# A change to a kernel

A Trainium2 kernel in raw Bass. Each change is traced through the code before it is run; then its result is given, and at the end why.

## The inputs

From the reference program:

~~~python
D_MODEL = 1024
BATCH = 1
SEQ = 512
DEPTH = 2
CHUNK = 64
Q_BLOCK = 128
MIX_WIDTH = D_MODEL
FOX_HEADS = 8
FOX_HEAD_DIM = 64
FOX_WIDTH = FOX_HEADS * FOX_HEAD_DIM
RET_HEADS = 4
RET_HEAD_DIM = 128
RET_WIDTH = RET_HEADS * RET_HEAD_DIM
IN_WIDTH = 3 * FOX_WIDTH + FOX_HEADS + 4 * RET_WIDTH
ROPE_BASE = 10000.0
N_GROUPS = 4
EXPERTS_PER_GROUP = 8
N_EXPERTS = N_GROUPS * EXPERTS_PER_GROUP
TOP_K_INNER = 2
D_EXPERT = D_MODEL // 2
DISPATCH_BLOCK = 128
RMS_EPS = 1e-6
kernel_name = 'hybrid_fox_retnet_hmoe_trunk'
_drawn_inputs = setup_inputs
def setup_inputs(seed: int = 0) -> dict:
    key = jax.random.key(seed)
    ks = jax.random.split(key, 14)
    f32 = jnp.float32
    def nrm(k, shape, scale):
        return jax.random.normal(k, shape, f32) * scale
    return {
        'x': nrm(ks[0], (BATCH, SEQ, D_MODEL), 1.0),
        'norm_mix_w': 1.0 + nrm(ks[1], (DEPTH, D_MODEL), 0.1),
        'w_in': nrm(ks[2], (DEPTH, D_MODEL, IN_WIDTH), D_MODEL ** -0.5),
        'fox_forget_b': jax.random.uniform(ks[3], (DEPTH, FOX_HEADS), f32, 1.0, 3.0),
        'w_out': nrm(ks[4], (DEPTH, MIX_WIDTH, D_MODEL), MIX_WIDTH ** -0.5),
        'norm_ffn_w': 1.0 + nrm(ks[5], (DEPTH, D_MODEL), 0.1),
        'w_router_group': nrm(ks[6], (DEPTH, D_MODEL, N_GROUPS), D_MODEL ** -0.5),
        'b_router_group': nrm(ks[7], (DEPTH, N_GROUPS), 0.01),
        'w_router_expert': nrm(ks[8], (DEPTH, D_MODEL, N_EXPERTS), D_MODEL ** -0.5),
        'b_router_expert': nrm(ks[9], (DEPTH, N_EXPERTS), 0.01),
        'w_expert_gate': nrm(ks[10], (DEPTH, N_EXPERTS, D_MODEL, D_EXPERT), D_MODEL ** -0.5),
        'w_expert_up': nrm(ks[11], (DEPTH, N_EXPERTS, D_MODEL, D_EXPERT), D_MODEL ** -0.5),
        'w_expert_down': nrm(ks[12], (DEPTH, N_EXPERTS, D_EXPERT, D_MODEL), D_EXPERT ** -0.5),
        'norm_final_w': 1.0 + nrm(ks[13], (D_MODEL,), 0.1),
    }
def setup_inputs(seed=0):
    import zlib
    import numpy as np
    out = dict(_drawn_inputs(seed))
    spreads = {}
    factors = {'b_router_group': 3.272}
    for name, (base, spread) in spreads.items():
        noise = np.random.default_rng([zlib.crc32(name.encode()), seed]).standard_normal(out[name].shape)
        drawn = base * np.exp(spread * noise) if base else spread * noise
        out[name] = __import__('jax').numpy.asarray(drawn.astype(out[name].dtype))
    for name, factor in factors.items():
        out[name] = (out[name] * factor).astype(out[name].dtype)
    return out
~~~

## The kernel

This version passes the check below. Parts that the changes do not touch are left out, as marked.

~~~python
import numpy as np
import concourse.bass as bass
from concourse import mybir
from contextlib import ExitStack
F32 = mybir.dt.float32
F32R = mybir.dt.float32r
I16 = mybir.dt.int16
I32 = mybir.dt.int32
ALU = mybir.AluOpType
ACT = mybir.ActivationFunctionType
AX = mybir.AxisListType
P = 128
DEPTH, T, D = 2, 512, 1024
NT = T // P
KC = D // P
FH, FD = 8, 64
RH, RD = 4, 128
CHUNK = 64
NG, EPG, TOPK = 4, 8, 2
NE = NG * EPG
DE = D // 2
EPS = 1e-6
ROPE_BASE = 10000.0
NEG = -3.0e38
SLOTS = 64
N_SMALL = 6 * DEPTH + 2 * (DEPTH - 1)
MAXBLK = T // SLOTS
NOV = max(k for k in range(NE * MAXBLK)
          if min(k, NE) * (SLOTS + 1) + max(k - NE, 0) * SLOTS <= T * TOPK)
NMORE = NOV + NOV % 2
NCOL = NE + NMORE
EMPTY = 2 * T
assert T & (T - 1) == 0
EXPERT = 2 * KC * DE + (DE // P) * D
RING = 3
TAIL = NE % RING or RING
SLAB = KC * P
# ... lines 38 to 45 left out
RAW, CUT = 2, 3
WR0 = 2 * EXPERT
WS0 = WR0 + RAW * SLAB
FP = FH // 2
# ... lines 50 to 54 left out
PLEN = P * NT * (NT + 1) // 2
# ... lines 56 to 60 left out
AREA = CS0 + 2 * T
# ... lines 62 to 75 left out
def pblk(qb):
    return P * qb * (qb + 1) // 2
def tblk(j):
    return sum(T - P * i for i in range(j))
def const_layout():
    parts = [("ident", P), ("mask", P), ("ones", P), ("lower", P), ("slot", P),
             ("g", NG), ("o", EPG), ("over", MAXBLK - 1), ("step", MAXBLK - 1), ("blk", NMORE),
             ("row", TOPK * NT), ("off", 1), ("eps", 1), ("one", 1), ("head", FH)]
    at, out = 0, {}
    for name, n in parts:
        out[name] = (at, at + n)
        at += n
    return out, at
CONST, NCONST = const_layout()
# ... lines 90 to 92 left out
    def put(name, v):
        c[:, CONST[name][0]:CONST[name][1]] = v
# ... lines 95 to 110 left out
    half = RD // 2
# ... lines 112 to 123 left out
KINDS = ("fq", "fk", "fv", "rq", "rk", "rv", "rg")
FF_COL = 3 * FH * FD
UNITS = ([("ff",)] + [(kind, i) for kind in ("fv", "rv") for i in range(4)]
         + [(kind, i) for i in range(4) for kind in ("fq", "fk")]
         + [(kind, i) for kind in ("rq", "rk", "rg") for i in range(4)])
COLUMN = {("ff",): FF_COL}
COLUMN.update({(kind, i): 512 * n + (0 if kind in ("fv", "rv") else P * i) + (FH if n >= 3 else 0)
               for n, kind in enumerate(KINDS) for i in range(4)})
NU = len(UNITS)
# ... lines 133 to 145 left out
    last = [("PT", FH - 2), ("PT", FH - 1)]
# ... lines 147 to 173 left out
STEPS = steps()
# ... lines 175 to 225 left out
WHERE, USES = banks()
def trunk_kernel(nc, x, norm_mix_w, w_in, fox_forget_b, w_out, norm_ffn_w, w_router_group, b_router_group,
                 w_router_expert, b_router_expert, w_expert_gate, w_expert_up, w_expert_down, norm_final_w,
                 const, rope, decay, number, out):
    with ExitStack() as ctx:
        def sb(name, shape, dt=F32):
            return ctx.enter_context(nc.sbuf_tensor(name, shape, dt))
        def sem(name):
            return ctx.enter_context(nc.semaphore(name))
        rows_dram = nc.dram_tensor("rows", [2 * T, 512], F32, kind="Internal").ap()
        area = sb("area", [P, AREA])
        area_base = nc.sbuf_base - 4 * AREA
        xres = sb("xres", [P, NT, D])
# ... lines 239 to 243 left out
        nfe = sb("nfe", [P, DEPTH, KC])
        fgb = sb("fgb", [FH, DEPTH])
        stat = sb("stat", [P, 32])
# ... lines 247 to 256 left out
        def k(name):
            return kst[:, CONST[name][0]:CONST[name][1]]
        def at(start, n, parts=P):
            return area[0:parts, start:start + n]
        def split(name, start, shape):
            return nc.alloc_sbuf_tensor_at(name, [P, *shape], F32R, offset=area_base + 4 * start)
# ... lines 263 to 288 left out
        wexp = [(at(s * EXPERT, 2 * KC * DE).rearrange("p (g c n) -> p g c n", g=2, c=KC),
                 at(s * EXPERT + 2 * KC * DE, (DE // P) * D).rearrange("p (c n) -> p c n", n=D))
                for s in range(RING)]
# ... lines 292 to 300 left out
        def rt(*shape):
            n = int(np.prod(shape))
            v = at(free[0], n)
            free[0] += n
            if len(shape) == 1:
                return v
            names = "abcd"[:len(shape)]
            return v.rearrange(f"p ({' '.join(names)}) -> p {' '.join(names)}",
                               **{c: s for c, s in zip(names, shape)})
        def rt_one_pass(name, *shape):
            start = -(-free[0] // 8) * 8
            free[0] = start + int(np.prod(shape))
            return split(name, start, list(shape))
# ... lines 314 to 342 left out
        bank = [ctx.enter_context(nc.psum_tensor(f"bank{i}", [P, 512], F32)) for i in range(8)]
        full = [sem(f"bank{i}_full") for i in range(8)]
        freed = [sem(f"bank{i}_free") for i in range(8)]
        s_const, s_small = sem("const_loaded"), sem("small_loaded")
        s_first = sem("first_layer_small_loaded")
        s_x = [sem(f"x{t}_loaded") for t in range(NT)]
        s_slab = [sem(f"slab{i}_loaded") for i in range(RAW)]
        s_whi, s_wlo = sem("slab_hi_ready"), sem("slab_lo_ready")
        s_hhi = sem("input_hi_ready")
        s_wo = [sem(f"w_out{i}_loaded") for i in range(2)]
        s_woh, s_wol = sem("w_out_hi_ready"), sem("w_out_lo_ready")
        s_mh, s_ml = sem("mixed_hi_ready"), sem("mixed_lo_ready")
# ... lines 355 to 380 left out
        s_xn2 = sem("ffn_xn_ready")
        s_rows = [sem(f"rows{i}_saved") for i in range(2)]
        s_rtw = sem("router_weights_scaled")
        s_sums = sem("sums_rounded")
        s_rin = sem("router_exp_asked")
        s_rexp = sem("router_exp_done")
        s_hot = sem("choices_ready")
        s_tabin = sem("one_hots_of_experts_ready")
        s_hots = sem("one_hots_of_slots_ready")
        s_tab = sem("tables_ready")
        s_wtin, s_wt = sem("slot_weight_one_hots_ready"), sem("slot_weights_ready")
        s_xgz = sem("gathered_rows_cleared")
        s_morein = sem("more_one_hots_ready")
        s_more = sem("further_tables_ready")
        s_wb = sem("ffn_weight_spread")
        s_w = [[sem(f"slot{s}_{n}_loaded") for n in ("gate_up_a", "gate_up_b", "down")] for s in range(RING)]
        s_gi = sem("gathers_issued")
        s_gat = [sem(f"rows_gathered{i}") for i in range(3)]
        s_xtf, s_xt = sem("block_transposed"), sem("block_input_ready")
        s_gh = sem("gate_up_half_done")
        s_gu, s_sg, s_h = sem("gate_up_done"), sem("silu_done"), sem("hidden_ready")
        s_hxf, s_hx = sem("hidden_transposed"), sem("hidden_t_ready")
        s_yf = sem("down_done")
        s_yh, s_yl = sem("block_output_hi_ready"), sem("block_output_lo_ready")
        s_oh = sem("slot_one_hot_ready")
        s_sf = [sem(f"spread{i}_done") for i in range(4)]
        s_sa = [sem(f"spread{i}_added") for i in range(4)]
        s_passed = sem("gpsimd_waits_passed")
        s_act = sem("scalar_chain")
        s_dve = sem("vector_chain")
        s_fw = sem("final_weight_loaded")
        s_fin_a, s_fin = sem("first_final_rows_ready"), sem("further_final_rows_ready")
        s_fxw = sem("first_final_rows_weighted")
        s_out = sem("out_stored")
        ov = [{n: sem(f"further{l}_{n}") for n in (
            "idx", "gathered", "weights", "xt_full", "xt", "gate_up", "silu", "hidden", "hx_full", "hx",
            "down", "onehot", "out_hi", "out_lo", "spread", "half_added", "added_half", "added")} for l in range(DEPTH)]
        def result(name, layer):
            b, n = WHERE[name]
            return b, layer * USES[b] + n + 1
        def is_full(eng, name, layer):
            b, n = result(name, layer)
            eng.wait_ge(full[b], n)
        def is_taken(eng, name, layer):
            b, n = result(name, layer)
            eng.wait_ge(freed[b], 2 * n)
        def may_fill(eng, name, layer):
            b, n = result(name, layer)
            if not isinstance(n, int) or n > 1:
                eng.wait_ge(freed[b], 2 * (n - 1))
        def spread_use(layer, e, t):
            return 2 * (layer * NE + e) + t // 2 + 1
        block = ctx.enter_context(nc.Block())
        @block.sync
        def _(sp):
            for t in range(NT):
                sp.dma_start(xres[:, t, :], x[0, t * P:(t + 1) * P, :]).then_inc(s_x[t], 16)
                if t == 0:
                    sp.dma_start(kst[:, :], const).then_inc(s_const, 16)
                if t == NT - 1:
                    sp.dma_start(tokn[:, :], number).then_inc(s_const, 16)
            def load_slab(layer, n):
# ... lines 443 to 446 left out
                if UNITS[n][0] in ("fv", "rv"):
                    r = 2 * P * UNITS[n][1]
                    sp.dma_start(slab[g % RAW].rearrange("p c n -> p (c n)").rearrange("p (c n) -> p c n", c=2),
                                 w_in[layer, r:r + 2 * P, c:c + 512].rearrange("(c p) n -> p c n", p=P)
                                 ).then_inc(s_slab[g % RAW], 16)
                else:
                    sp.dma_start(slab[g % RAW], w_in[layer, :, c:c + P].rearrange("(c p) n -> p c n", p=P)
                                 ).then_inc(s_slab[g % RAW], 16)
            def load_norms(l):
                if l:
                    sp.dma_start(nmw[:, l, :], norm_mix_w[l].rearrange("(c p) -> p c", p=P),
                                 allow_slow_non_contiguous=True).then_inc(s_small, 16)
                    sp.dma_start(fgb[:, l:l + 1], fox_forget_b[l].rearrange("(h a) -> h a", a=1)
                                 ).then_inc(s_small, 16)
                sp.dma_start(nfw[:, l, :], norm_ffn_w[l].rearrange("(c p) -> p c", p=P),
                             allow_slow_non_contiguous=True).then_inc(s_small, 16)
                sp.dma_start(nfe[:, l, :].rearrange("p (h j) -> p h j", h=2),
                             norm_ffn_w[l].rearrange("(h p j) -> p h j", h=2, j=4)).then_inc(s_small, 16)
            def load_router(l):
                sp.dma_start(rtw[:, l, :, 0:NG], w_router_group[l].rearrange("(c p) n -> p c n", p=P)
                             ).then_inc(s_small, 16)
                sp.dma_start(rtw[:, l, :, NG:], w_router_expert[l].rearrange("(c p) n -> p c n", p=P)
                             ).then_inc(s_small, 16)
                sp.dma_start(rtb[:, l, 0:NG], b_router_group[l:l + 1, :].broadcast_to([P, NG])
                             ).then_inc(s_small, 16)
                sp.dma_start(rtb[:, l, NG:], b_router_expert[l:l + 1, :].broadcast_to([P, NE])
                             ).then_inc(s_small, 16)
            def down_rows(layer, e):
                return w_expert_down[layer, bass.ds(e, 1), :, :].rearrange("a (b p j) n -> p (a b) (j n)", b=2, p=P)
            def load_rows(layer, e, slot, half, i):
                c0, c1 = KC // 2 * half, KC // 2 * (half + 1)
                weight = (w_expert_gate, w_expert_up)[i]
                sp.dma_start(wexp[slot][0][:, i, c0:c1, :].rearrange("p c n -> p (c n)"),
                             weight[layer, bass.ds(e, 1), P * c0:P * c1, :]
                             .rearrange("a (p c) n -> p (a c n)", p=P)).then_inc(s_w[slot][half], 16)
            def load_gate_up(layer, e, slot):
                for half in range(2):
                    for i in range(2):
                        load_rows(layer, e, slot, half, i)
            def load_down(layer, e, slot):
                sp.dma_start(wexp[slot][1].rearrange("p (b j) n -> p b (j n)", b=2), down_rows(layer, e)
                             ).then_inc(s_w[slot][2], 16)
            for layer in range(DEPTH):
                if layer == 0:
                    for n in range(RAW):
                        load_slab(layer, n)
                if layer > 0:
                    sp.wait_ge(s_yf, layer * NE)
                    sp.dma_start(at(DK0, T), decay[:, 0:T]).then_inc(s_decay, 16)
                    for i in range(4):
                        sp.wait_ge(s_sf[i], spread_use(layer - 1, NE - 1, NT - 1))
                    sp.dma_start(at(CS0, 2 * T), rope).then_inc(s_rope, 16)
                for n in range(RAW, NU):
                    load_slab(layer, n)
                    if layer == 0 and n == 6:
                        sp.dma_start(at(CS0, 2 * T), rope).then_inc(s_rope, 16)
                        sp.dma_start(at(DK0, T), decay[:, 0:T]).then_inc(s_decay, 16)
                    if layer == 0 and n in (8, 10):
                        load_router(n // 2 - 4)
                    if layer == 0 and n in (12, 14):
                        load_norms(n // 2 - 6)
                def load_w_out(i):
                    sp.dma_start(wo[i], w_out[layer, :, 512 * i:512 * (i + 1)].rearrange("(c p) n -> p c n", p=P)
                                 ).then_inc(s_wo[i], 16)
                is_full(sp, UNITS[-1], layer)
                load_w_out(0)
                is_full(sp, ("O", FH // 2 - 1), layer)
                sp.dma_start(at(DK0 + T, (RH - 1) * T), decay[:, T:]).then_inc(s_decay, 16)
                load_w_out(1)
                for half in range(2):
                    load_rows(layer, 0, 0, half, 1)
                sp.wait_ge(s_ret, RH * (layer + 1))
                load_gate_up(layer, 1, 1)
                load_down(layer, 1, 1)
                is_full(sp, ("wo", 3, 0), layer)
                load_down(layer, 2, 2)
                for half in range(2):
                    load_rows(layer, 2, 2, half, 0)
                is_full(sp, ("wo", 3, 1), layer)
                for i in range(2):
                    sp.wait_ge(s_rows[i], 16 * (NT // 2) * (layer + 1))
                for half in range(2):
                    load_rows(layer, 0, 0, half, 0)
                sp.wait_ge(s_gat[0], 16 * (layer * len(range(0, NE, 3)) + 1))
                load_down(layer, 0, 0)
                for half in range(2):
                    load_rows(layer, 2, 2, half, 1)
                def load_expert(e, slot):
                    for half, used in enumerate((s_gh, s_gu)):
                        sp.wait_ge(used, e + (layer * NE - RING + 1))
                        for i in range(2):
                            load_rows(layer, e, slot, half, i)
                    sp.wait_ge(s_yf, e + (layer * NE - RING + 1))
                    load_down(layer, e, slot)
                for e in range(RING, NE):
                    load_expert(e, e % RING)
                sp.wait_ge(s_yf, (layer + 1) * NE - 2)
                if layer + 1 < DEPTH:
                    for n in range(RAW):
                        load_slab(layer + 1, n)
                else:
                    sp.dma_start(at(FW0, D), norm_final_w.rearrange("(a n) -> a n", a=1).broadcast_to([P, D])
                                 ).then_inc(s_fw, 16)
                sp.wait_ge(s_more, layer + 1)
                n_more = sp.value_load(ovn[0:1, 0:1], min_val=0, max_val=NOV)
                sp.wait_ge(s_yf, (layer + 1) * NE - 1)
                o = ov[layer]
                with sp.If(n_more > 0):
                    with sp.Fori(0, NOV) as j:
                        with sp.If(n_more > j):
                            ex = sp.value_load(ove[0:1, bass.ds(j, 1)], min_val=0, max_val=NE - 1)
                            sp.wait_ge(o["idx"], j + 1)
                            for i, weight in enumerate((w_expert_gate, w_expert_up)):
                                sp.dma_start(wexp[0][0][:, i, :, :].rearrange("p (h c) n -> p h (c n)", h=2),
                                             weight[layer, bass.ds(ex, 1), :, :]
                                             .rearrange("a (h p c) n -> p (a h) (c n)", h=2, p=P)
                                             ).then_inc(o["weights"], 16)
                            sp.dma_start(wexp[0][1].rearrange("p (b j) n -> p b (j n)", b=2), down_rows(layer, ex)
                                         ).then_inc(o["weights"], 16)
            for t in range(NT):
                if t == 0:
                    sp.wait_ge(s_fin_a, 1)
                else:
                    sp.wait_ge(s_fin, t)
                sp.dma_start(out[0, t * P:(t + 1) * P, :], at(FN0 + t * D, D)).then_inc(s_out, 16)
            sp.wait_ge(s_out, 16 * NT)
        @block.gpsimd
        def _(pool):
            for layer in range(DEPTH):
                for n in range(NU):
                    g = layer * NU + n
# ... lines 578 to 599 left out
                def gather(e):
                    pool.indirect_dma_start(out=xg[e % 3], out_offset=None, in_=rows_dram,
                                            in_offset=bass.IndirectOffsetOnAxis(ap=gath[:, e:e + 1], axis=0),
                                            bounds_check=2 * T - 1, oob_is_err=False).then_inc(s_gat[e % 3], 16)
                    pool.sem_inc(s_gi, 1)
                for e in range(RING):
                    gather(e)
                for e in range(RING, NE):
                    pool.wait_ge(s_xtf, layer * NE + e - RING + 1)
                    pool.sem_inc(s_passed, 1)
                    gather(e)
# ... lines 611 to 614 left out
                with pool.If(n_more > 0):
                    with pool.Fori(0, NOV) as j:
                        with pool.If(n_more > j):
                            nc.gpsimd.tensor_copy(gcur[:, 0:1], gath[:, bass.ds(j + NE, 1)]).then_inc(o["idx"], 1)
                            pool.wait_ge(o["idx"], j + 1)
                            pool.sem_inc(s_passed, 1)
                            pool.indirect_dma_start(out=xg[0], out_offset=None, in_=rows_dram,
                                                    in_offset=bass.IndirectOffsetOnAxis(ap=gcur[:, 0:1], axis=0),
                                                    bounds_check=2 * T - 1, oob_is_err=False).then_inc(o["gathered"], 16)
                            pool.wait_ge(o["added"], j + 1)
# ... lines 625 to 627 left out
            pool.wait_ge(s_fw, 16)
            nc.gpsimd.tensor_tensor(at(FN0, D), xres[:, 0, :], at(FW0, D), ALU.mult).then_inc(s_fxw, 1)
            pool.wait_ge(s_fxw, 1)
            pool.wait_ge(s_rstd, DEPTH * NT + 1)
            nc.gpsimd.tensor_tensor(at(FN0, D), at(FN0, D), stat[:, 16:17].broadcast_to([P, D]), ALU.mult
                                    ).then_inc(s_fin_a, 1)
        @block.scalar
        def _(act):
            chain = [0]
            def link(ins):
                chain[0] += 1
                ins.then_inc(s_act, 1)
                act.wait_ge(s_act, chain[0])
            def rstd(src, t, junk, sig):
                link(nc.scalar.activation(junk, src, ACT.Square, accum_out=stat[:, t:t + 1]))
                link(nc.scalar.activation(stat[:, 8 + t:9 + t], stat[:, t:t + 1], ACT.Ln, bias=k("eps"),
                                          scale=1.0 / D))
                nc.scalar.activation(stat[:, 16 + t:17 + t], stat[:, 8 + t:9 + t], ACT.Exp, scale=-0.5
                                     ).then_inc(sig, 1)
            act.dma_start(nmw[:, 0, :], norm_mix_w[0].rearrange("(c p) -> p c", p=P), allow_slow_non_contiguous=True
# ... lines 648 to 651 left out
            for layer in range(DEPTH):
                def split_slab(n, layer=layer):
                    g = layer * NU + n
                    act.wait_ge(s_slab[g % RAW], 16 * (g // RAW + 1))
                    nc.scalar.activation(w_hi[g % CUT][:, :, :], slab[g % RAW], ACT.Copy).then_inc(s_whi, 1)
# ... lines 657 to 670 left out
                else:
                    act.wait_ge(s_small, 16 * N_SMALL)
                rot = layer * 2 * RH
                srow = layer * FH * NT
                for s in STEPS:
# ... lines 676 to 765 left out
                    elif kind == "RV":
# ... lines 767 to 769 left out
                        if r < 2:
                            act.wait_ge(s_gate, RH * (layer + 1))
                        else:
                            act.wait_ge(s_ret, layer * RH + r - 1)
                        nc.scalar.activation(tmp[r % 2], bank[b][:, :], ACT.Square).then_inc(s_sq, 1)
# ... lines 775 to 783 left out
                    elif kind == "wo" and s[2] == 1:
                        t = s[1]
                        act.wait_ge(s_xmid, layer * NT + t + 1)
                        if t >= 2:
                            act.wait_ge(s_rows[t % 2], 16 * (layer * (NT // 2) + t // 2))
                        rstd(xres[:, t, :], t, xn2[t % 2], s_rstd2)
                    if s in UNITS and UNITS.index(s) + CUT < NU:
                        if kind in ("fv", "rv"):
                            if s[1] < 3:
                                act.wait_ge(s_vm, layer * 6 + (0 if kind == "fv" else 3) + s[1] + 1)
                        else:
                            is_full(act, s, layer)
                        split_slab(UNITS.index(s) + CUT)
# ... lines 797 to 802 left out
                def expert(e):
                    g = layer * NE + e + 1
                    act.wait_ge(s_gu, g)
                    nc.scalar.activation(sg, bank[1][:, 0:256], ACT.Silu).then_inc(s_sg, 1)
                    if e == 0:
                        act.wait_ge(s_wt, layer + 1)
                    if e == NE - 1:
                        act.preload_act_table_set("natural_log_exp_and_others")
                        if layer + 1 < DEPTH:
                            for n in range(RAW):
                                split_slab(n, layer + 1)
                    act.wait_ge(s_yf, g)
                    nc.scalar.activation(y_hi[e % 2][:, :], bank[3][:, :], ACT.Copy, scale=slot_w[:, e:e + 1]
                                         ).then_inc(s_yh, 1)
# ... lines 817 to 821 left out
                with act.If(n_more > 0):
                    with act.Fori(0, NOV) as j:
                        with act.If(n_more > j):
                            act.wait_ge(o["gate_up"], j + 1)
                            nc.scalar.activation(sg, bank[1][:, 0:256], ACT.Silu).then_inc(o["silu"], 1)
                            act.wait_ge(o["down"], j + 1)
                            nc.scalar.activation(y_hi[1][:, :], bank[3][:, :], ACT.Copy,
                                                 scale=slot_w[:, bass.ds(j + NE, 1)]).then_inc(o["out_hi"], 1)
                expert(NE - 1)
            for t in range(NT):
                for half in range(2):
                    act.wait_ge(s_sa[2 * (t % 2) + half], spread_use(DEPTH - 1, NE - 1, t))
                rstd(xres[:, t, :], t, at(PB0, D), s_rstd)
        @block.vector
        def _(dve):
            chain = [0]
            def link(ins):
                chain[0] += 1
                ins.then_inc(s_dve, 1)
                dve.wait_ge(s_dve, chain[0])
            tt, ts, red = nc.vector.tensor_tensor, nc.vector.tensor_scalar, nc.vector.tensor_reduce
            def ffn_rows(layer, t):
                dve.wait_ge(s_rstd2, layer * NT + t + 1)
                ts(xn2[t % 2].rearrange("p (h j q) -> p h j q", h=2, j=4),
                   xres[:, t, :].rearrange("p (h q j) -> p h j q", h=2, j=4), stat[:, 16 + t:17 + t], None, ALU.mult
                   ).then_inc(s_xn2, 1)
            def over(v, n):
                return v.unsqueeze(1).broadcast_to([P, n, v.shape[1]])
            def each(v, n):
                return v.unsqueeze(len(v.shape)).broadcast_to([*v.shape, n])
            def first_of(scores, best, index, onehot, scratch, n):
                link(tt(scratch, scores, each(best, n), ALU.is_equal))
                link(tt(scratch, scratch, over(index, NT), ALU.mult))
                link(red(i1, scratch, AX.X, ALU.min))
                link(tt(onehot, over(index, NT), each(i1, n), ALU.is_equal))
            a12f = a12.rearrange("p k t g e -> p k t (g e)")
            def picked(i, v):
                link(tt(rsel, a12f, v, ALU.mult))
                link(red(pick[:, i, :, :], rsel, AX.X, ALU.add))
                return pick[:, i, :, :].rearrange("p k t -> p (k t)")
            def rows_of(layer, name, c0, c1):
                b, n = result(name, layer)
                is_full(dve, name, layer)
                ts(gath[:, c0:c1], bank[b][:, 0:c1 - c0], k("off"), None, ALU.add).then_inc(freed[b], 1)
                return ts(slot_tok[:, c0:c1], bank[b][:, 0:c1 - c0], float(EMPTY), None, ALU.add)
            def slot_weights(layer):
                dve.wait_ge(s_rexp, 2 * layer + 2)
# ... lines 869 to 879 left out
            def route(layer):
# ... lines 881 to 903 left out
                for c in range(TOPK):
                    own = slice(NT * c, NT * (c + 1))
                    tt(hot_slot[:, own, :], over(k("slot"), NT), each(p_rank[:, own], P), ALU.is_equal
                       ).then_inc(s_hots, 1)
                for i in range(2):
                    dve.wait_ge(s_rows[i], 16 * (NT // 2) * (layer + 1))
                link(nc.vector.tensor_copy(wbig, each(nfe[:, layer, :].rearrange("p (h j) -> p j h", h=2), SLOTS)))
                b, n = result(("table",), layer)
                rows_of(layer, ("table",), 0, NE).then_inc(freed[b], 1)
                is_taken(dve, ("table",), layer)
                dve.sem_inc(s_tab, 1)
            def normalise(layer, t):
                dve.wait_ge(s_rstd, layer * NT + t + 1)
                ts(xn_mix[:, t, :], xres[:, t, :], stat[:, 16 + t:17 + t], None, ALU.mult).then_inc(s_xn, 1)
            def final_rows(t):
                if t == 1:
                    dve.wait_ge(s_fw, 16)
                dve.wait_ge(s_rstd, DEPTH * NT + t + 1)
                nc.vector.scalar_tensor_tensor(out=at(FN0 + t * D, D), in0=xres[:, t, :], scalar=stat[:, 16 + t:17 + t],
                                               in1=at(FW0, D), op0=ALU.mult, op1=ALU.mult).then_inc(s_fin, 1)
            def further(layer):
# ... lines 925 to 950 left out
            for layer in range(DEPTH):
# ... lines 952 to 957 left out
                for s in STEPS:
# ... lines 959 to 966 left out
                    elif kind == "ff":
                        b, n = result(s, layer)
                        is_full(dve, s, layer)
                        z, az, ln = at(PB0, T, FH), at(PB0 + T, T, FH), at(PB0 + 2 * T, T, FH)
                        ts(z, bank[b][0:FH, :], fgb[:, layer:layer + 1], None, ALU.add).then_inc(freed[b], 2)
                        is_taken(dve, s, layer)
                        link(ts(at(PB0 + 3 * T, T, FH), z, -1.0, None, ALU.mult))
# ... lines 974 to 1001 left out
                    elif kind == "gate":
                        i = s[1]
                        if layer == 0 and s[1:] == (RH - 1, 2):
                            dve.wait_ge(s_small, 16 * N_SMALL)
                            for l in range(DEPTH):
                                tt(rtw[:, l, :, :], rtw[:, l, :, :], each(nfw[:, l, :], NG + NE), ALU.mult
# ... lines 1008 to 1015 left out
                        elif s[2] == 1:
                            dve.wait_ge(s_gln, done)
                            stt(out=buf, in0=g, scalar=0.0, in1=buf, op0=ALU.min, op1=ALU.subtract
                                ).then_inc(s_glog, 1)
                        else:
                            dve.wait_ge(s_gexp, done)
                            tt(g, g, buf, ALU.mult).then_inc(s_gate, 1)
                    elif kind == "S":
# ... lines 1024 to 1033 left out
                        for h, row in heads:
# ... lines 1035 to 1039 left out
                            pr = prob[h % 4][:, pblk(qb):pblk(qb) + P * (qb + 1)]
                            ts(pr, pr, share, None, ALU.mult).then_inc(s_prob, 1)
                    elif kind == "RS":
                        r, j = s[1], s[2]
# ... lines 1044 to 1095 left out
                def take_input(e):
                    dve.wait_ge(s_xtf, layer * NE + e + 1)
                    tt(at(XT0, 512), bank[0][:, :], wbig_flat, ALU.mult).then_inc(s_xt, 1)
                def gated_product():
                    return tt(hh.rearrange("p (j q) -> p j q", j=2), sg.rearrange("p (q j) -> p j q", j=2),
                              bank[1][:, 256:512].rearrange("p (q j) -> p j q", j=2), ALU.mult)
                def low_part(e, weight):
                    return nc.vector.scalar_tensor_tensor(out=y_lo[e % 2][:, :], in0=bank[3][:, :], scalar=weight,
                                                          in1=y_hi[e % 2][:, :].bitcast(F32), op0=ALU.mult,
                                                          op1=ALU.subtract)
                def slot_one_hot(e, token):
                    return ts(onehot[e % 2][:, :], tokn[:, :], token, None, ALU.is_equal)
                def add_spread(e, t):
                    for half in range(2):
                        i = 2 * (t % 2) + half
                        u = spread_use(layer, e, t)
                        if u > 2:
                            dve.wait_ge(s_sa[i], u - 2)
                        dve.wait_ge(s_sf[i], u)
                        xs = xres[:, t, 512 * half:512 * (half + 1)]
                        tt(xs, xs, bank[4 + i][:, :], ALU.add).then_inc(s_sa[i], 1)
                def expert(e):
                    g = layer * NE + e + 1
                    dve.wait_ge(s_sg, g)
                    gated_product().then_inc(s_h, 1)
                    dve.wait_ge(s_hxf, g)
                    nc.vector.tensor_copy(at(HX0, 256), bank[2][:, 0:256]).then_inc(s_hx, 1)
                    if e < NE - 2:
                        take_input(e + 1)
                    slot_one_hot(e, slot_tok[:, e:e + 1]).then_inc(s_oh, 1)
                    if e and e < NE - 1:
                        for t in range(2):
                            add_spread(e - 1, t)
                    if e == NE - 1:
                        for t in range(2, 4):
                            add_spread(e - 1, t)
                    dve.wait_ge(s_yh, g)
                    low_part(e, slot_w[:, e:e + 1]).then_inc(s_yl, 1)
                    if e and e < NE - 1:
                        for t in range(2, 4):
                            add_spread(e - 1, t)
# ... lines 1137 to 1150 left out
                with dve.If(n_more > 0):
                    with dve.Fori(0, NOV) as j:
                        with dve.If(n_more > j):
# ... lines 1154 to 1161 left out
                            dve.wait_ge(o["out_hi"], j + 1)
                            low_part(1, slot_w[:, bass.ds(j + NE, 1)]).then_inc(o["out_lo"], 1)
                            for part in range(2):
                                dve.wait_ge(o["spread"], j * 2 + (part + 1))
# ... lines 1166 to 1186 left out
        def _(pe):
            mm, tr = nc.tensor.matmul, nc.tensor.transpose
            ident = k("ident")
            def table(o, hot_col, n, ready=None):
                for i in range(TOPK * NT):
                    if ready is not None and i % NT == 0:
                        pe.wait_ge(s_hots, ready + i // NT + 1)
                    last = mm(o[:, 0:n], hot_slot[:, i, :], hot_col[:, i, 0:n], start=(i == 0),
                              stop=(i == TOPK * NT - 1))
                return last
            def weight_table(o, hot_col):
                for i in range(TOPK * NT):
                    last = mm(o, hot_slot[:, i, :].bitcast(F32), hot_col[:, i, :], start=(i == 0),
                              stop=(i == TOPK * NT - 1))
                return last
            pe.wait_ge(s_const, 32)
            for layer in range(DEPTH):
                srow = layer * FH * NT
                for s in STEPS:
# ... lines 1206 to 1263 left out
                    elif kind == "S":
# ... lines 1265 to 1278 left out
                        for h, _, rows in pair:
                            mm(bank[2 + h % 2][:, 0:width], head[rows, h:h + 1].broadcast_to([32 + FH, P]),
                               forget[rows, 0:width], start=False, stop=True).then_inc(full[2 + h % 2], 1)
                        continue
                    elif kind == "PT":
# ... lines 1284 to 1315 left out
                    elif kind in ("begin", "wo"):
                        t, half = s[1], s[2]
                        split_at = KC - 3
                        for c in range(split_at if s[:2] == ("wo", 0) else 0, split_at if kind == "begin" else KC):
                            if t == 0:
                                pe.wait_ge(s_ml, layer * KC + c + 1)
# ... lines 1322 to 1327 left out
                    elif kind == "fT":
                        t, half = s[1], s[2]
                        is_taken(pe, ("wo", t, half), layer)
                        for c in range(4):
                            cc = 4 * half + c
                            last = tr(o[:, P * c:P * (c + 1)], xres[:, t, P * cc:P * (cc + 1)], ident)
                    elif kind == "lg":
                        t, half = s[1], s[2]
# ... lines 1336 to 1357 left out
                    if kind == "PV":
                        done = s[2] == NT - 1
                    elif kind == "lg":
                        done = s[2] == 1
                    elif kind == "begin":
                        done = False
                    else:
                        done = True
                    if done:
                        last.then_inc(full[b], 1)
                pe.wait_ge(s_tab, layer + 1)
                def input_transpose(e):
                    pe.wait_ge(s_gat[e % 3], 16 * (layer * per(e % 3) + e // 3 + 1))
                    for j in range(4):
                        last = tr(bank[0][:, P * j:P * (j + 1)], xg[e % 3][:, P * j:P * (j + 1)], ident)
                    last.then_inc(s_xtf, 1)
                def spread(parity, t):
                    for w_, part in enumerate((y_hi[parity], y_lo[parity])):
                        for half in range(2):
                            rows = slice(SLOTS * half, SLOTS * (half + 1))
                            yield mm(bank[4 + 2 * (t % 2) + half][:, :], onehot[parity][rows, P * t:P * (t + 1)],
                                     part[rows, :], start=(w_ == 0), stop=(w_ == 1))
                def spread_block(e, tiles):
                    g = layer * NE + e + 1
                    pe.wait_ge(s_oh, g)
                    pe.wait_ge(s_yl, g)
                    for t in tiles:
                        for half in range(2):
                            u = spread_use(layer, e, t)
                            if u > 1:
                                pe.wait_ge(s_sa[2 * (t % 2) + half], u - 1)
                        made = list(spread(e % 2, t))
                        for half in range(2):
                            made[2 + half].then_inc(s_sf[2 * (t % 2) + half], 1)
                def gate_up(slot, before_half=None):
                    w = wexp[slot][0]
                    for c in range(KC):
                        if before_half is not None and c % (KC // 2) == 0:
                            before_half(c // (KC // 2))
                        for half in range(2):
                            last = mm(bank[1][SLOTS * half:SLOTS * (half + 1), :], xT[:, c % 4, c // 4, :],
                                      w[:, :, c, 256 * half:256 * (half + 1)], start=(c == 0), stop=(c == KC - 1))
                        if before_half is not None and c == KC // 2 - 1:
                            last.then_inc(s_gh, 1)
                    return last
                def hidden_transpose():
                    for j in range(2):
                        last = tr(bank[2][:, P * j:P * (j + 1)], hh[:, P * j:P * (j + 1)], ident)
                    return last
                def down(slot):
                    w = wexp[slot][1]
                    for c in range(4):
                        for half in range(2):
                            last = mm(bank[3][SLOTS * half:SLOTS * (half + 1), :], hx[:, c % 2, c // 2, :],
                                      w[:, c, 512 * half:512 * (half + 1)], start=(c == 0), stop=(c == 3))
                    return last
                def per(i):
                    return len(range(i, NE, RING))
                def expert(e):
                    i, g = e % RING, layer * NE + e + 1
                    loads = 16 * (layer * per(i) + e // RING + 1)
                    pe.wait_ge(s_xt, g)
                    gate_up(i, lambda half: pe.wait_ge(s_w[i][half], loads * 2)).then_inc(s_gu, 1)
                    if e and e < NE - 1:
                        spread_block(e - 1, (0, 1))
                    if e == NE - 1:
                        spread_block(e - 1, (2, 3))
                    pe.wait_ge(s_h, g)
                    hidden_transpose().then_inc(s_hxf, 1)
                    if e < NE - 2:
                        input_transpose(e + 1)
                    pe.wait_ge(s_hx, g)
                    pe.wait_ge(s_w[i][2], loads)
                    down(i).then_inc(s_yf, 1)
                    if e and e < NE - 1:
                        spread_block(e - 1, (2, 3))
                input_transpose(0)
                for e in range(NE - 1):
                    if e == 1:
                        for name in (("rank",), ("table",), ("wtab",)):
                            is_taken(pe, name, layer)
                        pe.wait_ge(s_morein, layer + 1)
                        b = WHERE[("more",)][0]
                        may_fill(pe, ("more",), layer)
                        table(bank[b], hot_more, NMORE)
                        weight_table(bank[b][:, NMORE:2 * NMORE], hot_more_w).then_inc(full[b], 1)
                        is_taken(pe, ("more",), layer)
                    expert(e)
# ... lines 1446 to 1448 left out
                with pe.If(n_more > 0):
# ... lines 1450 to 1452 left out
                    with pe.Fori(0, NOV) as j:
                        with pe.If(n_more > j):
# ... lines 1455 to 1459 left out
                            pe.wait_ge(o["weights"], (j + 1) * 48)
                            gate_up(0).then_inc(o["gate_up"], 1)
                            pe.wait_ge(o["hidden"], j + 1)
                            hidden_transpose().then_inc(o["hx_full"], 1)
                            pe.wait_ge(o["hx"], j + 1)
                            down(0).then_inc(o["down"], 1)
                            pe.wait_ge(o["onehot"], j + 1)
                            pe.wait_ge(o["out_lo"], j + 1)
# ... lines 1468 to 1477 left out
_INS = ["x", "norm_mix_w", "w_in", "fox_forget_b", "w_out", "norm_ffn_w", "w_router_group", "b_router_group",
        "w_router_expert", "b_router_expert", "w_expert_gate", "w_expert_up", "w_expert_down", "norm_final_w"]
def kernel(**inputs):
# ... lines 1481 to 1486 left out
    for name, a in [(n, _np.ascontiguousarray(inputs[n])) for n in _INS] + list(constants().items()):
        arrays[f"in_{name}_dram"] = a
        args[name] = nc.dram_tensor(f"in_{name}_dram", a.shape, _mybir.dt.from_np(a.dtype), kind="ExternalInput").ap()
    args["out"] = nc.dram_tensor("out_dram", (1, T, D), F32, kind="ExternalOutput").ap()
# ... lines 1491 to 1494 left out
~~~

## The check

Each version is built for the chip and then run in the instruction-level simulator with its race detector on. The run must end, and the outputs must be finite and agree with the reference within bounds. A version can fail by a data race, a semaphore race, a deadlock, NaN or inf, wrong values, a read of memory that it has not written, or a refusal by the build. The simulator fills memory that was never written with NaN and refuses most reads of bytes that still belong to an earlier tile.

## Change 1, to the kernel above

~~~diff
--- before.py
+++ after.py
@@ -393,11 +393,10 @@
         s_morein = sem("more_one_hots_ready")
         s_more = sem("further_tables_ready")
         s_wb = sem("ffn_weight_spread")
-        s_w = [[sem(f"slot{s}_{n}_loaded") for n in ("gate_up_a", "gate_up_b", "down")] for s in range(RING)]
+        s_w = [[sem(f"slot{s}_{n}_loaded") for n in ("gate_up", "down")] for s in range(RING)]
         s_gi = sem("gathers_issued")
         s_gat = [sem(f"rows_gathered{i}") for i in range(3)]
         s_xtf, s_xt = sem("block_transposed"), sem("block_input_ready")
-        s_gh = sem("gate_up_half_done")
         s_gu, s_sg, s_h = sem("gate_up_done"), sem("silu_done"), sem("hidden_ready")
         s_hxf, s_hx = sem("hidden_transposed"), sem("hidden_t_ready")
         s_yf = sem("down_done")
@@ -460,8 +459,7 @@
                                  ).then_inc(s_small, 16)
                 sp.dma_start(nfw[:, l, :], norm_ffn_w[l].rearrange("(c p) -> p c", p=P),
                              allow_slow_non_contiguous=True).then_inc(s_small, 16)
-                sp.dma_start(nfe[:, l, :].rearrange("p (h j) -> p h j", h=2),
-                             norm_ffn_w[l].rearrange("(h p j) -> p h j", h=2, j=4)).then_inc(s_small, 16)
+                sp.dma_start(nfe[:, l, :], norm_ffn_w[l].rearrange("(p c) -> p c", c=KC)).then_inc(s_small, 16)
             def load_router(l):
                 sp.dma_start(rtw[:, l, :, 0:NG], w_router_group[l].rearrange("(c p) n -> p c n", p=P)
                              ).then_inc(s_small, 16)
@@ -473,19 +471,19 @@
                              ).then_inc(s_small, 16)
             def down_rows(layer, e):
                 return w_expert_down[layer, bass.ds(e, 1), :, :].rearrange("a (b p j) n -> p (a b) (j n)", b=2, p=P)
-            def load_rows(layer, e, slot, half, i):
-                c0, c1 = KC // 2 * half, KC // 2 * (half + 1)
+            def load_rows(layer, e, slot, i, c0=0, c1=KC):
                 weight = (w_expert_gate, w_expert_up)[i]
                 sp.dma_start(wexp[slot][0][:, i, c0:c1, :].rearrange("p c n -> p (c n)"),
-                             weight[layer, bass.ds(e, 1), P * c0:P * c1, :]
-                             .rearrange("a (p c) n -> p (a c n)", p=P)).then_inc(s_w[slot][half], 16)
+                             weight[layer, e, :, :].rearrange("(p c) n -> p c n", p=P)[:, c0:c1, :]
+                             .rearrange("p c n -> p (c n)")).then_inc(s_w[slot][0], 16)
             def load_gate_up(layer, e, slot):
-                for half in range(2):
+                parts = [(0, KC)] if e < NE - 1 else [(0, KC // 2), (KC // 2, KC)]
+                for c0, c1 in parts:
                     for i in range(2):
-                        load_rows(layer, e, slot, half, i)
+                        load_rows(layer, e, slot, i, c0, c1)
             def load_down(layer, e, slot):
                 sp.dma_start(wexp[slot][1].rearrange("p (b j) n -> p b (j n)", b=2), down_rows(layer, e)
-                             ).then_inc(s_w[slot][2], 16)
+                             ).then_inc(s_w[slot][1], 16)
             for layer in range(DEPTH):
                 if layer == 0:
                     for n in range(RAW):
@@ -513,29 +511,23 @@
                 is_full(sp, ("O", FH // 2 - 1), layer)
                 sp.dma_start(at(DK0 + T, (RH - 1) * T), decay[:, T:]).then_inc(s_decay, 16)
                 load_w_out(1)
-                for half in range(2):
-                    load_rows(layer, 0, 0, half, 1)
+                load_rows(layer, 0, 0, 1)
                 sp.wait_ge(s_ret, RH * (layer + 1))
                 load_gate_up(layer, 1, 1)
                 load_down(layer, 1, 1)
                 is_full(sp, ("wo", 3, 0), layer)
                 load_down(layer, 2, 2)
-                for half in range(2):
-                    load_rows(layer, 2, 2, half, 0)
+                load_rows(layer, 2, 2, 0)
                 is_full(sp, ("wo", 3, 1), layer)
                 for i in range(2):
                     sp.wait_ge(s_rows[i], 16 * (NT // 2) * (layer + 1))
-                for half in range(2):
-                    load_rows(layer, 0, 0, half, 0)
+                load_rows(layer, 0, 0, 0)
                 sp.wait_ge(s_gat[0], 16 * (layer * len(range(0, NE, 3)) + 1))
                 load_down(layer, 0, 0)
-                for half in range(2):
-                    load_rows(layer, 2, 2, half, 1)
+                load_rows(layer, 2, 2, 1)
                 def load_expert(e, slot):
-                    for half, used in enumerate((s_gh, s_gu)):
-                        sp.wait_ge(used, e + (layer * NE - RING + 1))
-                        for i in range(2):
-                            load_rows(layer, e, slot, half, i)
+                    sp.wait_ge(s_gu, e + (layer * NE - RING + 1))
+                    load_gate_up(layer, e, slot)
                     sp.wait_ge(s_yf, e + (layer * NE - RING + 1))
                     load_down(layer, e, slot)
                 for e in range(RING, NE):
@@ -557,9 +549,9 @@
                             ex = sp.value_load(ove[0:1, bass.ds(j, 1)], min_val=0, max_val=NE - 1)
                             sp.wait_ge(o["idx"], j + 1)
                             for i, weight in enumerate((w_expert_gate, w_expert_up)):
-                                sp.dma_start(wexp[0][0][:, i, :, :].rearrange("p (h c) n -> p h (c n)", h=2),
+                                sp.dma_start(wexp[0][0][:, i, :, :].rearrange("p c n -> p (c n)"),
                                              weight[layer, bass.ds(ex, 1), :, :]
-                                             .rearrange("a (h p c) n -> p (a h) (c n)", h=2, p=P)
+                                             .rearrange("a (p c) n -> p (a c n)", p=P)
                                              ).then_inc(o["weights"], 16)
                             sp.dma_start(wexp[0][1].rearrange("p (b j) n -> p b (j n)", b=2), down_rows(layer, ex)
                                          ).then_inc(o["weights"], 16)
@@ -843,7 +835,7 @@
             def ffn_rows(layer, t):
                 dve.wait_ge(s_rstd2, layer * NT + t + 1)
                 ts(xn2[t % 2].rearrange("p (h j q) -> p h j q", h=2, j=4),
-                   xres[:, t, :].rearrange("p (h q j) -> p h j q", h=2, j=4), stat[:, 16 + t:17 + t], None, ALU.mult
+                   xres[:, t, :].rearrange("p (q h j) -> p h j q", h=2, j=4), stat[:, 16 + t:17 + t], None, ALU.mult
                    ).then_inc(s_xn2, 1)
             def over(v, n):
                 return v.unsqueeze(1).broadcast_to([P, n, v.shape[1]])
@@ -1397,8 +1389,6 @@
                         for half in range(2):
                             last = mm(bank[1][SLOTS * half:SLOTS * (half + 1), :], xT[:, c % 4, c // 4, :],
                                       w[:, :, c, 256 * half:256 * (half + 1)], start=(c == 0), stop=(c == KC - 1))
-                        if before_half is not None and c == KC // 2 - 1:
-                            last.then_inc(s_gh, 1)
                     return last
                 def hidden_transpose():
                     for j in range(2):
@@ -1416,8 +1406,13 @@
                 def expert(e):
                     i, g = e % RING, layer * NE + e + 1
                     loads = 16 * (layer * per(i) + e // RING + 1)
+                    rows = 2 * loads + (32 * layer if i == (NE - 1) % RING else 0)
                     pe.wait_ge(s_xt, g)
-                    gate_up(i, lambda half: pe.wait_ge(s_w[i][half], loads * 2)).then_inc(s_gu, 1)
+                    if e < NE - 1:
+                        pe.wait_ge(s_w[i][0], rows)
+                        gate_up(i).then_inc(s_gu, 1)
+                    else:
+                        gate_up(i, lambda half: pe.wait_ge(s_w[i][0], rows + 32 * half)).then_inc(s_gu, 1)
                     if e and e < NE - 1:
                         spread_block(e - 1, (0, 1))
                     if e == NE - 1:
@@ -1427,7 +1422,7 @@
                     if e < NE - 2:
                         input_transpose(e + 1)
                     pe.wait_ge(s_hx, g)
-                    pe.wait_ge(s_w[i][2], loads)
+                    pe.wait_ge(s_w[i][1], loads)
                     down(i).then_inc(s_yf, 1)
                     if e and e < NE - 1:
                         spread_block(e - 1, (2, 3))
~~~

### Trace

1. Hunks in order.
 - `s_w[slot]` shrinks from three semaphores to two: `gate_up` and `down`. `s_gh` goes.
 - `nfe` is loaded as `(p c) -> p c`.
 - `load_rows` takes a chunk range and views weight rows as `(p c)`, incrementing `s_w[slot][0]`. `load_gate_up` makes two DMAs, or four for expert NE-1. `load_down` increments `s_w[slot][1]`.
 - The layer prologue calls `load_rows` once per matrix. For the gate/up loads `load_expert` waits on `s_gu` only.
 - The further-block load uses `(p c)` rows with a `p (c n)` destination.
 - `ffn_rows` reads `xres` as `(q h j)`.
 - `gate_up` loses the `s_gh` increment.
 - PE `expert` waits on `s_w[i][0]` with `rows`, and the last expert waits in two steps. The down wait is moved to index 1.

2. Do the new row layouts agree? `ffn_rows` writes position h*512 + j*128 + q from feature q*8 + h*4 + j. `input_transpose` puts column block j on partitions q, and the matmul takes `xT[:, c % 4, c // 4, :]`, so j = c%4 and h = c//4. Chunk c on partition p is therefore feature 8p + c. The weights: `"(p c) n -> p c n"` puts row 8p + c at chunk c. For c=0, p=1 it is row 8 on both sides; for c=5, p=2 it is row 21 on both; for c=7, p=127 it is 1023 on both. The layouts match.

3. Is the norm weight in the same order? `wbig` is built from `nfe[:, layer, :].rearrange("p (h j) -> p j h", h=2)`, so entry (p, j, h) is `nfe[p, 4h+j]`, now `norm_ffn_w[8p + 4h + j]`. That is the feature of step 2. The router still uses `nfw` with `(c p)` against `fT` transposes of `xres` in chunks of 128; neither is altered. Still one DMA for `nfe`, so `16 * N_SMALL` keeps its count.

4. Shapes of the new DMAs. `weight[layer, e, :, :]` is [1024, 512]; the view is [128, 8, 512], then sliced to c0:c1 and merged to [128, (c1-c0)*512]. Within a partition chunk c steps 512 elements, so `(c n)` is contiguous and mergeable. The destination `wexp[slot][0][:, i, c0:c1, :]` is contiguous per partition too. The full form is 4096 floats per partition, 16 KiB, on 128 partitions. In the further block, `"a (p c) n -> p (a c n)"` has a=1 and the destination is [128, 4096]. Row 8p + c again agrees with `gate_up(0)`. It makes three DMAs as before, so `(j + 1) * 48` holds.

5. Removed block `s_gh`: its only printed wait was in `load_expert`. The replacement is `sp.wait_ge(s_gu, e + (layer * NE - RING + 1))`. For e=3, layer 0 the threshold is 1, meaning expert 0's gate/up is done before slot 0 is overwritten. For e=17 it is 15, expert 14, slot 2. For e=31 it is 29, expert 28, slot 1. `gate_up(...).then_inc(s_gu, 1)` sits on the last matmul, and the tensor page of the Trainium skill says matmuls complete in program order. Both halves are therefore read before being replaced, and the overwrite is ordered.

6. Prologue: slot 0 gets up early and gate later, slot 2 gets gate early and up later, slot 1 gets both. Each gives 2 × 16 = 32 to its `gate_up` semaphore. The places in the order where these loads are issued are unchanged. PE's first waits: e=0 gives loads=16, rows=32; e=1 and e=2 also 32. Each needs every issued increment of its expert, so none of these waits can be met early.

7. Middle trip, layer 0, e=16: slot 1, e//3=5, loads=96, rows=192. Experts 1, 4, 7, 10, 13, 16 give 6 × 32 = 192. Expert 19's load waits for expert 16's `s_gu`, which follows this wait, so it cannot contribute. Exact.

8. Last expert of layer 0: e=31, i=1, per(1)=11, e//3=10, loads=176, rows=352. Before it slot 1 holds 10 × 32 = 320. `load_gate_up` takes `[(0, KC // 2), (KC // 2, KC)]`, four DMAs of 16 each, ending at 384. PE waits for 352 at c=0 and `rows + 32 * half` = 384 at c=4. Layer 1, e=1: 2*16*(11+1) + 32 = 416 = 384 + 32. Layer 1, e=31: 2*16*22 + 32 = 736, then 768 = 2 × 384. The totals therefore balance and no wait is out of reach; a deadlock from counts is closed.

9. Can the 352 wait be met by the wrong DMAs? The four are issued by `for c0, c1 in parts: for i in range(2): load_rows(...)` with no wait between, all incrementing `s_w[1][0]`: gate chunks 0-3, up 0-3, gate 4-7, up 4-7. From 320, the wait needs any 32 of 64 unit increments. The Trainium skill's "DMA: Bandwidth & Descriptors" says that each of the k engines posts its own +1, that they finish independently, and that completion is not FIFO per issuing engine. It gives this case directly: with two DMAs in flight on one semaphore, a wait for the first can pass on the later one's early increments.

10. Example: fourteen engines finish all four DMAs, giving 56, while two have finished none. The count is 376, past 352, yet the partitions served by those two still lack chunks 0-3. The matmuls at c=0 read `w[:, :, 0, ...]` of slot 1, which those transfers are still writing. Does anything else order the read? PE waits `s_xt` for input, then this; `s_xt` concerns `xT` only. SP's `s_gu` wait at 29 comes before all four. Nothing closes it.

11. Was this so before the change? The old code gave halves separate semaphores `gate_up_a` and `gate_up_b`, each waited at `loads * 2`, the whole of what had been issued on it. The second step at 384 in the new code is likewise the whole sum, so only the first step is ambiguous. Some other loads in the printed code use a separate semaphore for each piece, such as `s_x[t]` and `s_wo[i]`.

12. Down: `s_w[i][1]` gets 16 per expert, and the wait at `loads` matches (e=31: 176 = 11 × 16). Index 2 remains in no printed line. `gate_up(0)` in the further block has no `before_half`, which is legal.

13. Weighing: layouts, counts and slot reuse hold. The fault met first is the wait for 352 in layer 0, expert 31, which increments from the first or second pair of loads can meet; it is present on every schedule as a property of the wait, while the resulting read of half-loaded weights is only possible. The forecast is a semaphore race, with a data race on slot 1's weights as the next candidate. Parts of `further`, `route` and `steps` are left out and carry no weight here.

Verdict before the run: it fails with a semaphore race (chance of passing: 17 in 100).

### Result

The version failed with a semaphore race.

~~~text
SemaphoreRace: PE (I-9932) waits for semaphore $181 slot1_gate_up_loaded >= 352, which can be met by SP (I-316) (incremented it to 336), SP (I-317) (incremented it to 352) and also by SP (I-318) (incremented it to 368), SP (I-319) (incremented it to 384): on hardware the wait may pass after either.
~~~

## Trying a fix

Step 9 found it: PE's wait for slot1_gate_up_loaded >= 352 counts I-316 and I-317, the chunk 0-3 loads, yet I-318 and I-319, the chunk 4-7 loads raising it to 384, can also fill it. The second pair needs its own semaphore; no other printed wait needs mending.

~~~diff
--- before.py
+++ after.py
@@ -395,4 +395,5 @@
         s_wb = sem("ffn_weight_spread")
         s_w = [[sem(f"slot{s}_{n}_loaded") for n in ("gate_up", "down")] for s in range(RING)]
+        s_w_last = sem("last_gate_up_b_loaded")
         s_gi = sem("gathers_issued")
         s_gat = [sem(f"rows_gathered{i}") for i in range(3)]
@@ -476,5 +477,6 @@
                 sp.dma_start(wexp[slot][0][:, i, c0:c1, :].rearrange("p c n -> p (c n)"),
                              weight[layer, e, :, :].rearrange("(p c) n -> p c n", p=P)[:, c0:c1, :]
-                             .rearrange("p c n -> p (c n)")).then_inc(s_w[slot][0], 16)
+                             .rearrange("p c n -> p (c n)")
+                             ).then_inc(s_w_last if e == NE - 1 and c0 else s_w[slot][0], 16)
             def load_gate_up(layer, e, slot):
                 parts = [(0, KC)] if e < NE - 1 else [(0, KC // 2), (KC // 2, KC)]
@@ -1407,5 +1409,5 @@
                     i, g = e % RING, layer * NE + e + 1
                     loads = 16 * (layer * per(i) + e // RING + 1)
-                    rows = 2 * loads + (32 * layer if i == (NE - 1) % RING else 0)
+                    rows = 2 * loads
                     pe.wait_ge(s_xt, g)
                     if e < NE - 1:
@@ -1413,5 +1415,6 @@
                         gate_up(i).then_inc(s_gu, 1)
                     else:
-                        gate_up(i, lambda half: pe.wait_ge(s_w[i][0], rows + 32 * half)).then_inc(s_gu, 1)
+                        gate_up(i, lambda half: pe.wait_ge(s_w_last if half else s_w[i][0],
+                                                           32 * (layer + 1) if half else rows)).then_inc(s_gu, 1)
                     if e and e < NE - 1:
                         spread_block(e - 1, (0, 1))
~~~

Slot 1 now gets 11 × 32 = 352 a layer on its gate_up semaphore, so `rows = 2 * loads` gives 352 for expert 31, 384 for layer 1's expert 1 and 704 at the end, each the whole sum issued. The new semaphore reaches 32, then 64. It replaces part of what the change freed, so the semaphore total stays below the passing version's. The remaining risk is a fault hidden behind this one, in values or left-out lines; layouts agreed in the trace. Chance of passing: 90 in 100.

The patched version passed the check.

The run confirms that the message is gone and that the values agree; the patched version was not run on a chip. The patch cures the fault: each half of expert 31's load is waited for on its own semaphore, at the whole sum issued there. It gives up one of the four semaphores that the change removed, and keeps the two-step wait. The hunks were run together, so none is proven alone.

## Why change 1 failed

A wait proves that the DMAs it counts have landed only if increments of other DMAs cannot fill its count. The DMA page gives the reason: engines finish independently and each posts its own +1. Before the change, `gate_up_a` and `gate_up_b` protected these lines.

By the DMA page a chip could be harmed too: the first matmuls may read slot 1 chunks still being written (not run).

The trace in hindsight. The forecast was right. Steps 8 and 9 decided it, and both hold: step 8 supplied the counts, and step 9 saw that the loads of the second pair could fill the first wait. The message names both pairs as able to meet the wait, as step 13 did. The second candidate there, the half-loaded weights of slot 1, goes with the same repair, and the patched version passed the check. Step 11's remark about other loads covers printed lines only.

To carry over. When loads of several pieces increment one semaphore, look at each wait for the increments that it does not count: unless these are ordered after the wait, or after the increments that it counts, the engines of a later piece can meet the wait for an earlier one.
